# A change to a kernel

A Trainium2 kernel in raw Bass. Each change is traced through the code before it is run; then its result is given, and at the end why.

## The inputs

From the reference program:

~~~python
D_MODEL = 1024
BATCH = 1
SEQ = 512
DEPTH = 2
GRID_W = 64
CTX_LEN = 256
D_MIX = D_MODEL
D_RWKV = D_MIX // 4
RWKV_HEAD_DIM = 64
RWKV_HEADS = D_RWKV // RWKV_HEAD_DIM
DECAY_LORA = 64
ICL_LORA = 64
D_CONV = D_MIX // 4
CONV_WIDTH = 3
D_ATTN = D_MIX // 2
DIFF_HEAD_DIM = 64
DIFF_V_DIM = 2 * DIFF_HEAD_DIM
DIFF_HEADS = D_ATTN // DIFF_V_DIM
Q_BLOCK = 128
ROPE_THETA = 10000.0
ROPE_AXIS_DIM = DIFF_HEAD_DIM // 2
NORM_EPS = 1e-6
RWKV_GN_EPS = 64e-5
IN_SPLITS = (D_RWKV, D_RWKV, D_RWKV, DECAY_LORA, DECAY_LORA, ICL_LORA, ICL_LORA, D_RWKV,
             D_CONV, D_CONV, D_CONV, D_CONV,
             D_ATTN, D_ATTN, D_ATTN, D_ATTN)
D_IN = 4 * D_RWKV + 2 * DECAY_LORA + 2 * ICL_LORA + 4 * D_CONV + 4 * D_ATTN
CHUNK = 64
N_LEFT_CHUNKS = 8
BAND = (N_LEFT_CHUNKS + 1) * CHUNK
HEAD_DIM = 64
N_HEADS_A = 8
N_HEADS_B = 8
A_W = N_HEADS_A * HEAD_DIM
B_W = N_HEADS_B * HEAD_DIM
MIX_W = A_W + B_W
REL_CLIP = 256
LRU_WIDTH = D_MODEL
LRU_BLOCKS = 4
CONV_WIDTH_2 = 4
def setup_inputs(seed=0):
    out = dict(first_inputs(seed))
    for name, value in second_inputs(seed + 1).items():
        if name != "x":
            out[name + "_2"] = value
    return out
def setup_inputs(seed=0):
    import zlib
    import numpy as np
    out = dict(_drawn_inputs(seed))
    spreads = {}
    factors = {'rwkv_w_up': 5.761,
     'rwkv_ln_g': 3.906,
     'rwkv_ln_b': 30.235,
     'diff_subln_g': 2.734,
     'rg_b_a_2': 58.555,
     'rg_b_i_2': 27.394}
    for name, (base, spread) in spreads.items():
        noise = np.random.default_rng([zlib.crc32(name.encode()), seed]).standard_normal(out[name].shape)
        drawn = base * np.exp(spread * noise) if base else spread * noise
        out[name] = __import__('jax').numpy.asarray(drawn.astype(out[name].dtype))
    for name, factor in factors.items():
        out[name] = (out[name] * factor).astype(out[name].dtype)
    return out
~~~

## The kernel

This version passes the check below. Parts that the changes do not touch are left out, as marked.

~~~python
import itertools
import math
from contextlib import ExitStack
import numpy as np
import concourse.bass as bass
from concourse import mybir
ALU = mybir.AluOpType
ACT = mybir.ActivationFunctionType
AXX = mybir.AxisListType.X
F32 = mybir.dt.float32
F32R = mybir.dt.float32r
P = 128
# ... lines 13 to 15 left out
TOK = SEQ + CTX
# ... lines 17 to 32 left out
    at, out = start, {}
# ... lines 34 to 39 left out
def constant_columns():
    cols, parts = {}, []
    def put(name, a):
        cols[name] = (sum(p.shape[1] for p in parts), a.shape[1])
# ... lines 44 to 53 left out
        before = t[:, None] < s[None, :] if d == 0 else t[:, None] > s[None, :]
# ... lines 55 to 73 left out
    return cols, np.concatenate(parts, 1)
CONST_AT, _CONST = constant_columns()
NCONST = _CONST.shape[1]
def build_program(nc, t, out):
    with ExitStack() as ctx:
# ... lines 79 to 105 left out
        def arena(name, shape, dt=F32, off=0):
            size = int(np.prod(shape[1:])) * 4
            assert off + size <= arena_size, (name, off + size, arena_size)
            return place(name, shape, dt, at=at_a + off)
# ... lines 110 to 113 left out
        K1 = 1024
# ... lines 115 to 120 left out
        PW = [ctx.enter_context(nc.psum_tensor(f"PW{i}", [P, 1024], F32)) for i in range(4)]
# ... lines 122 to 129 left out
        class Signal:
            def __init__(self, name, total):
                self.sem, self.base = S(name), totals.get(name, 0)
                totals[name] = self.base + total
            def at(self, n):
                return self.base + n
# ... lines 136 to 170 left out
        def sp_stage(sp, st):
            def do(i, last):
                for u, (v, k0, kb, c0, cstep, o, first, fin) in enumerate(st["body"]):
                    g = i * st["U"] + (st["g0"] + u)
                    wait_pos(sp, S("w_split"), g - 1)
                    sp.dma_start(wraw[:, u % 2, 0:kb, :], v[:, k0:k0 + kb, bass.ds(i * cstep + c0, P)]) \
                        .then_inc(S(f"w_landed{u % 2}"), 16)
            run_turns(sp, st, do)
        def hi_part(act, i, st, u, desc):
# ... lines 180 to 184 left out
            act.activation(whi[:, slot, 0:kb, :], wraw[:, slot, 0:kb, :], ACT.Copy).then_inc(S("w_hi"), 1)
        def lo_part(dve, i, st, u, desc):
# ... lines 187 to 190 left out
            dve.tensor_tensor(wlo[:, slot, 0:kb, :], wraw[:, slot, 0:kb, :], whi[:, slot, 0:kb, :].bitcast(F32),
                              ALU.subtract).then_inc(S("w_split"), 1)
        def in_spare(st, i, u):
            return "spare" in st and isinstance(i, int) and i == 1 and u == 0
        def split_and_evac(eng, which, part, st):
            def do(i, last):
                if "tail" in st and last:
                    st["tail"][which](eng, st)
                    return
                for u, desc in enumerate(st["body"]):
# ... lines 201 to 205 left out
                    if "beside" in st and which in st["beside"]:
                        st["beside"][which](eng, i * st["U"] + u)
                    o = desc[5]
                    if desc[7] and st["outs"][o][0] == which:
# ... lines 210 to 216 left out
                    if desc[7] and which == "dve" and "after" in st:
                        st["after"](eng, i, o)
                    if desc[7] and which == "act" and "after_act" in st:
                        st["after_act"](eng, i, o)
            run_turns(eng, st, do)
            if which == "dve" and "after_dve" in st:
                st["after_dve"](eng)
        def pe_ramp(pe, st, ramp, accs, rhs, n):
# ... lines 225 to 231 left out
            for k in range(8):
                pe.wait_ge(ramp.rounded.sem, ramp.rounded.at(k + 1))
# ... lines 234 to 243 left out
        def pe_stage(pe, st):
            def do(i, last):
# ... lines 246 to 248 left out
                if "ramp" in st and isinstance(i, int) and i == 0:
                    for _ in pe_ramp(pe, st, st["ramp"], [PW[o][:, 0:st["ntok"]] for o in range(2)], st["rhs"], st["ntok"]):
                        pass
                    return
                for u, (v, k0, kb, c0, cstep, o, first, fin) in enumerate(st["body"]):
# ... lines 254 to 281 left out
        class Dense:
            def __init__(self, name, units, rhs, ready=None, split_next=True, first=None, spare=None):
# ... lines 284 to 293 left out
                self.full = Signal("seg_full", sum(not s[4] for s in self.segs))
                self.free = [Signal(f"seg_free{b}", (n + 1 - b) // 2) for b in range(2)]
# ... lines 296 to 312 left out
            def pe_two_parts(self, e):
# ... lines 314 to 331 left out
                for _ in range(self.chunks(0) + self.chunks(1) - 8):
                    yield
            def pe_ramp(self, e):
# ... lines 335 to 348 left out
                for _ in range(self.chunks(0) + self.chunks(1) - 8):
                    yield
            def evacuated(self, u, j=0):
                i = self.where[u, j]
                return self.free[i % 2].sem, self.free[i % 2].at(i // 2 + 1)
# ... lines 354 to 412 left out
        def spin(e, i, count):
            for _ in range(count):
# ... lines 415 to 418 left out
        def to(dest, func=ACT.Copy, ntok=None):
# ... lines 420 to 455 left out
        def sp_rows(sp):
            def rows(i, at, ap, n):
                sp.dma_start(VR[at:at + n, i, :], ap).then_inc(S("vec_rows"), 16)
                n_rows[0] += 16
            for l in range(DEPTH):
                r = LROW
                one = lambda name, a: rows(l, r[name], a.rearrange("(k p) -> k p", p=P), a.shape[0] // P)
# ... lines 463 to 475 left out
            rows(2, b["rg_conv_w"], t["rg_conv_w_2"][0, :, 0].rearrange("j (k p) -> (j k) p", p=P), 32)
            rows(2, b["rg_conv_b"], t["rg_conv_b_2"][0].rearrange("(k p) -> k p", p=P), 8)
            rows(2, b["b_a"], t["rg_b_a_2"][0].rearrange("j (k p) -> (j k) p", p=P), 8)
            rows(2, b["b_i"], t["rg_b_i_2"][0].rearrange("j (k p) -> (j k) p", p=P), 8)
            rows(2, b["lam"], t["rg_lambda_2"][0].rearrange("(k p) -> k p", p=P), 8)
            for n, key in (("mix_pre", "norm_mix_pre_2"), ("mix_post", "norm_mix_post_2"),
                           ("ffn_pre", "norm_ffn_pre_2"), ("ffn_post", "norm_ffn_post_2")):
                rows(2, b[n], t[key].rearrange("l (k p) -> (l k) p", p=P), 16)
# ... lines 484 to 496 left out
        rooted, low_done = Signal("pre_rounded", NB), Signal("pre_low", NB)
# ... lines 498 to 515 left out
        def act_mod_rows(act, i):
# ... lines 517 to 519 left out
            act.activation(mrow[:, i % 2, :], bank(4 + i % 2), ACT.Copy).then_inc(S("mod_rows"), 1)
# ... lines 521 to 577 left out
        def dve_inputs(dve):
# ... lines 579 to 613 left out
            def low(b):
                dve.wait_ge(rooted.sem, rooted.at(b + 1))
                dve.tensor_tensor(hlo[:, b, :], htmp[:, b % 2, :], hhi[:, b, :].bitcast(F32), ALU.subtract) \
# ... lines 617 to 630 left out
        def dve_lambdas(dve):
            dve.wait_ge(S("lam_exps"), 1)
            for l in range(DEPTH):
                init = 0.8 - 0.6 * math.exp(-0.3 * l)
                dve.tensor_tensor(sm[:, 8 + l:9 + l], sm[:, 4 + 2 * l + 1:4 + 2 * l + 2],
                                  sm[:, 4 + 2 * l:4 + 2 * l + 1], ALU.subtract)
                dve.drain()
                dve.tensor_scalar(sm[:, 8 + l:9 + l], sm[:, 8 + l:9 + l], init, None, ALU.subtract)
# ... lines 639 to 664 left out
        def act_inputs(act):
# ... lines 666 to 691 left out
            def rounded(b):
                act.wait_ge(S("h_scaled"), b + 1)
                act.activation(hhi[:, b, :], htmp[:, b % 2, :], ACT.Copy).then_inc(rooted.sem, 1)
            for b in range(2):
                rounded(b)
            for i in range(2, 4):
                act_mod_rows(act, i)
            for b in range(2, NB):
                rounded(b)
# ... lines 701 to 713 left out
        def stream_phase(*sts, before=(), pe=None, dve=None, act=None):
# ... lines 715 to 717 left out
            def engine(which, stage, after):
                def run(e):
                    for part in before:
                        if which in part:
                            part[which](e)
# ... lines 723 to 736 left out
        def squares_beside(name, m, place_at, make_stage):
            ring = place_at(f"msq_{name}", [P, 2, TOK], 0)
            total = place_at(f"msum_{name}", [P, TOK], 6 * K1)
            added, squared = Signal("squares_added", NB - 1), Signal("squares_made", NB)
            def ev(eng, i, o, acc):
# ... lines 742 to 744 left out
                eng.activation(ring[:, o, 0:w], acc, ACT.Square).then_inc(squared.sem, 1)
                d = m[:, bass.ds(i * 2 + o, 1), 0:w].rearrange("p a n -> p (a n)")
                return eng.activation(d, acc, ACT.Copy)
            st = make_stage(ev)
            def add(eng, i, o):
# ... lines 750 to 753 left out
                eng.tensor_tensor(total[:, 0:w], total[:, 0:w], ring[:, o, 0:w], ALU.add)
# ... lines 755 to 761 left out
            def all_but_last(e):
# ... lines 763 to 765 left out
                if "summed" in st:
                    e.wait_ge(squared.sem, squared.at(NB))
                    e.matmul(PW[2][:, 0:SEQ], ones, ring[:, 1, 0:SEQ], start=False, stop=True).then_inc(st["summed"].sem, 1)
            st["after_pe"] = all_but_last
            st["squares"] = ring, total, added
            st["squared"] = squared
            return st, ring[:, 1, :], dict(dve=zero, act=table)
# ... lines 773 to 776 left out
        def post_norm(name, m, last, ntok, gcol):
            segs = SEGS[ntok]
            _, root, rstd, tmp = norm_buffers("post" + name)
            summed, rooted, xnew = (Signal(f"post_{n_}", c) for n_, c in (("summed", 1), ("rooted", 1), ("x", NB)))
# ... lines 781 to 803 left out
        class Edge:
            CUT = ((0, SEQ), (SEQ, TOK))
            def __init__(self, name, m, gpost, gpre, shift):
# ... lines 807 to 809 left out
                self.multiplied, self.ctx_squared, self.ctx_added = (
                    Signal("edge_multiplied", 2), Signal("squares_made", 2), Signal("squares_added", 1))
                self.branch_squared = stages[-1]["squared"]
                self.summed1, self.rooted1, self.xnew = (Signal(f"post_{n_}", c) for n_, c in (
                    ("summed", 2), ("rooted", 2), ("x", 2 * NB)))
                self.made, self.summed, self.rooted, self.scaled, self.rounded, self.low = (
                    Signal(f"pre_{n_}", c) for n_, c in (("squares", 2 * NB), ("summed", 2 * NB), ("rooted", 2),
                                                         ("scaled", 2 * NB), ("rounded", 2 * NB), ("low", 2 * NB)))
            def squares(self, n):
                return self.branch_squared.sem, self.branch_squared.at(NB - 2 + n)
            def pe_tail(self, e, st):
                i, (rhi, rlo) = st["iters"] - 1, st["rhs"]
                ring, total, added = st["squares"]
# ... lines 823 to 851 left out
            def act_tail(self, a, st):
                i = st["iters"] - 1
                ring, total, added = st["squares"]
                def out(u, s):
                    s0, s1 = self.CUT[s]
                    a.activation(ring[:, u, s0:s1], PW[u][:, s0:s1], ACT.Square).then_inc(self.branch_squared.sem, 1)
                    return a.activation(self.m[:, 2 * i + u, s0:s1], PW[u][:, s0:s1], ACT.Copy)
# ... lines 859 to 877 left out
            def dve_tail(self, v, st):
                i = st["iters"] - 1
                ring, total, added = st["squares"]
                def add(s, signal):
                    s0, s1 = self.CUT[s]
                    v.wait_ge(*self.squares(2 * s + 1))
                    v.tensor_tensor(total[:, s0:s1], total[:, s0:s1], ring[:, 0, s0:s1], ALU.add)
# ... lines 885 to 929 left out
            def act_round(self, a, s, b):
                s0, s1 = self.CUT[s]
                a.wait_ge(self.scaled.sem, self.scaled.at(NB * s + b + 1))
                a.activation(hhi[:, b, s0:s1], self.tmp[:, b % 2, s0:s1], ACT.Identity, bias=self.shift(b, s)) \
                 .then_inc(self.rounded.sem, 1)
            def dve_low(self, v, s, b):
                s0, s1 = self.CUT[s]
                v.wait_ge(self.rounded.sem, self.rounded.at(NB * s + b + 1))
                v.scalar_tensor_tensor(out=hlo[:, b, s0:s1], in0=self.tmp[:, b % 2, s0:s1], scalar=self.shift(b, s),
                                       in1=hhi[:, b, s0:s1].bitcast(F32), op0=ALU.add, op1=ALU.subtract).then_inc(self.low.sem, 1)
            def ready(self, k):
                return self.low.sem, self.low.at(k + 1)
            def first(self, k):
                return self.rounded.sem, self.rounded.at(k + 1)
# ... lines 944 to 947 left out
            def act(self, a, st):
# ... lines 949 to 955 left out
                a.activation(self.spare[0], wraw[:, 0], ACT.Copy).then_inc(S("w_hi"), 1)
                self.act_root1(a, 1)
            def dve(self, v, st):
                for _ in self.lat:
# ... lines 960 to 968 left out
                v.tensor_tensor(self.spare[1], wraw[:, 0], self.spare[0].bitcast(F32), ALU.subtract).then_inc(S("w_split"), 1)
        def pre_norm(name, ntok, gcol, shift, xnew=None, into=None):
# ... lines 971 to 974 left out
            made, summed, rooted, scaled, rounded, low_done = (
                Signal(f"pre_{n_}", c) for n_, c in (("squares", NB), ("summed", NB), ("rooted", 1),
                                                     ("scaled", NB), ("rounded", NB), ("low", NB)))
            def act(a):
# ... lines 979 to 988 left out
                for b in range(NB):
# ... lines 990 to 992 left out
                    ins.then_inc(rounded.sem, 1)
# ... lines 994 to 1000 left out
            def dve(v):
                def low(b):
                    v.wait_ge(rounded.sem, rounded.at(b + 1))
                    for s, (s0, s1) in enumerate(segs):
                        ins = v.scalar_tensor_tensor(out=to_lo[:, b, s0:s1], in0=tmp[:, b % 2, s0:s1], scalar=shift(b, s),
                                                     in1=to_hi[:, b, s0:s1].bitcast(F32), op0=ALU.add, op1=ALU.subtract)
# ... lines 1007 to 1019 left out
        class Ramp:
            def __init__(self, name, m, gpost, gpre, into):
# ... lines 1022 to 1027 left out
                (self.summed1, self.rooted1, self.xnew, self.squared, self.summed,
                 self.rounded, self.low, self.rooted) = (Signal(n_, c) for n_, c in (
# ... lines 1030 to 1046 left out
            def act(self, a, st):
                a.wait_ge(self.summed1.sem, self.summed1.at(1))
                inverse_root(a, self.root1, self.work, self.halves(PW[2][:, 0:SEQ]), D, epsc[:, 0:1]).then_inc(self.rooted1.sem, 1)
                for b in range(NB):
                    a.wait_ge(self.xnew.sem, self.xnew.at(b + 1))
                    a.activation(self.into[0][:, b, 0:SEQ], xT[:, b, 0:SEQ], ACT.Identity, scale=self.gpre(b)) \
                     .then_inc(self.rounded.sem, 1)
# ... lines 1054 to 1056 left out
                if "spare" in st:
                    a.wait_ge(S("w_landed0"), (st["g0"] // 2 + 1) * 16 + 16)
                    a.activation(st["spare"][0][:], wraw[:, 0], ACT.Copy).then_inc(S("w_hi"), 1)
                a.wait_ge(self.summed.sem, self.summed.at(NB))
                inverse_root(a, self.rstd, self.work, self.halves(PW[3][:, 0:SEQ]), D, epsc[:, 0:1]).then_inc(self.rooted.sem, 1)
            def dve(self, v, st):
# ... lines 1063 to 1073 left out
                if "spare" in st:
                    v.wait_ge(S("w_hi"), st["g0"] + 3)
                    v.tensor_tensor(st["spare"][1][:], wraw[:, 0], st["spare"][0][:].bitcast(F32), ALU.subtract).then_inc(S("w_split"), 1)
                v.wait_ge(self.rooted.sem, self.rooted.at(1))
            def dve_low(self, v, b):
                v.wait_ge(self.rounded.sem, self.rounded.at(b + 1))
                v.scalar_tensor_tensor(out=self.into[1][:, b, 0:SEQ], in0=xT[:, b, 0:SEQ], scalar=self.gpre(b),
                                       in1=self.into[0][:, b, 0:SEQ].bitcast(F32), op0=ALU.mult, op1=ALU.subtract) \
# ... lines 1082 to 1084 left out
        def split_mix(ntok):
            hr, low_done = Signal("mix_rounded", NB), Signal("mix_low", NB)
            def act(a):
                for b in range(NB):
                    a.activation(hhi[:, b, 0:ntok], mix[:, b, 0:ntok], ACT.Copy).then_inc(hr.sem, 1)
            def dve(v):
                for b in range(NB):
                    v.wait_ge(hr.sem, hr.at(b + 1))
                    v.tensor_tensor(hlo[:, b, 0:ntok], mix[:, b, 0:ntok], hhi[:, b, 0:ntok].bitcast(F32),
                                    ALU.subtract).then_inc(low_done.sem, 1)
            return dict(act=act, dve=dve, ready=lambda k: (low_done.sem, low_done.at(k + 1)))
        def conv_mixer(l, full, before, late=None):
# ... lines 1097 to 1104 left out
            units = [dict(w=kview(t["w_in"][l]), k0=0, kb=8, col=C_CONV + P * j, segs=SEGS[n],
                          evac=put(j, ACT.Silu if j >= 6 else ACT.Copy)) for hp in range(2) for j in (2 + hp, 4 + hp, hp, 6 + hp)]
            dense = Dense(f"conv{l}", units, (hhi, hlo), ready=before[-1]["ready"] if late else edge.ready,
                          **({} if late else dict(first=edge.first, spare=edge.spare)))
            def evacuated(v, i):
                for j in range(len(units[i]["segs"])):
                    v.wait_ge(*dense.evacuated(i, j))
            def dve_conv(v, hp):
                evacuated(v, 4 * hp)
                evacuated(v, 4 * hp + 1)
# ... lines 1115 to 1126 left out
            def dve_gated(v, hp):
                evacuated(v, 4 * hp + 2)
                v.tensor_tensor(y[:, 0:n], y[:, 0:n], cb[:, hp, 0:n], ALU.mult)
                v.drain()
                evacuated(v, 4 * hp + 3)
# ... lines 1132 to 1144 left out
            for i in range(8):
                for c in range(dense.chunks(i)):
# ... lines 1147 to 1153 left out
                    if late and c == 10:
                        order.append(("rows", MFIRST + i))
# ... lines 1156 to 1163 left out
            def pe_program(e):
# ... lines 1165 to 1170 left out
                for name, i in order:
                    if name == "unit":
                        next(units_, None)
                    elif name == "rows":
# ... lines 1175 to 1179 left out
            def act_program(a):
# ... lines 1181 to 1186 left out
                for name, i in order:
                    if name == "unit":
                        next(units_, None)
                    elif name == "rows":
# ... lines 1191 to 1231 left out
        def attention(l, full):
            n = TOK if full else SEQ
            w = kview(t["w_in"][l])
            q, k, vch, vtok = (arena(f"a{n_}{l}", [P, 2, TOK], off=6 * j * K1) for j, n_ in enumerate("qkvt"))
            z = arena(f"az{l}", [P, 4, TOK], off=24 * K1)
            pr = arena(f"apr{l}", [P, 2, 2, TOK], off=36 * K1)
            AT = arena(f"aAT{l}", [P, NT, 512], off=48 * K1)
# ... lines 1239 to 1244 stand in the diff
            HS = 6 if full else 4
            steps = [(h, qt) for h in range(4) for qt in range(HS)]
            ns = len(steps)
            def keys(i):
                return (SEQ, 2) if steps[i][1] >= 4 else (0, NT)
            def put(dest, h):
                return lambda a, s0, s1, acc: a.activation(dest[:, h, s0:s1], acc, ACT.Copy)
            def ringed(dest, h, sig, count):
                def ev(a, s0, s1, acc):
                    if h >= 2 and s0 == 0:
                        a.wait_ge(sig.sem, sig.at(count))
                    return a.activation(dest[:, h % 2, s0:s1], acc, ACT.Copy)
# ... lines 1257 to 1259 left out
            sc_, mx, ex, cb_, tr, at, vt, vk, pv, osq, osum, ort, omix, roped = (
                Signal(f"attn_{nm}", c) for nm, c in (
                    ("scores", 2 * ns), ("max", 2 * ns), ("exps", 2 * ns), ("combined", ns), ("turned", ns2),
                    ("AT", ns2), ("vturn", 8), ("vtok", 8), ("out", nf), ("out_read", nf), ("sums", nf), ("root", nf),
                    ("normed", nf), ("roped", 8)))
            units = []
            for h in range(4):
                for j, (dest, c0, m) in enumerate(((q, C_AQ, n), (k, C_AK, TOK), (vch, C_AV, TOK))):
                    ev = ringed(dest, h, *((sc_, 2 * HS * (h - 1)), (sc_, 2 * HS * (h - 1)), (vt, 2 * (h - 1)))[j])
                    units.append(dict(w=w, k0=0, kb=8, col=c0 + P * h, segs=SEGS[m], evac=ev))
# ... lines 1270 to 1272 left out
            def evacuated(e, u):
                for j in range(len(units[u]["segs"])):
                    e.wait_ge(*dense.evacuated(u, j))
            def final_of(h, is_ctx):
                return 2 * h + is_ctx if full else h
            def turns_before(i):
                return sum(1 if steps[x][1] >= 4 else 2 for x in range(i))
            def pe_scores(e, i):
# ... lines 1281 to 1296 stand in the diff
                nk = keys(i)[1]
                return (range(0, min(4, nk)), range(4, nk))[half]
            def pe_turn(e, i, half):
                kts = part(i, half)
                if not kts:
                    return
                e.wait_ge(cb_.sem, cb_.at(i + 1))
# ... lines 1304 to 1309 left out
            def pe_vturn(e, h, half):
                if half == 0:
                    evacuated(e, 3 * h + 2)
# ... lines 1313 to 1338 left out
            def act_exps(a, i):
# ... lines 1340 to 1342 left out
                for j in range(2):
                    a.wait_ge(mx.sem, mx.at(2 * i + j + 1))
                    a.activation(pr[:, i % 2, j, 0:nk * P], Sc[j][:, 0:nk * P], ACT.Exp, scale=scale,
                                 bias=st[:, 2 + j:3 + j], accum_out=st[:, 4 + j:5 + j]).then_inc(ex.sem, 1)
            def act_at(a, i, half):
                h, qt = steps[i]
# ... lines 1349 to 1352 left out
                if qt in (0, 4) and half == 0 and h:
                    a.wait_ge(pv.sem, pv.at(final_of(h - 1, qt == 4) + 1))
                A, qq = (ATc, qt - 4) if qt >= 4 else (AT, qt)
                m = len(kts)
                a.activation(A[:, kts[0]:kts[0] + m, qq * P:(qq + 1) * P],
                             bank(6)[:, 0:m * P].rearrange("p (a b) -> p a b", b=P), ACT.Copy).then_inc(at.sem, 1)
            def act_vtok(a, h, half):
# ... lines 1360 to 1362 left out
                c0, c1 = ((0, 512), (512, TOK))[half]
                a.activation(vtok[:, h % 2, c0:c1], bank(7)[:, 0:c1 - c0], ACT.Copy).then_inc(vk.sem, 1)
            def act_out(a, h, is_ctx):
# ... lines 1366 to 1370 left out
                a.activation(osb[:, 0, 0:w], bank(7)[:, 0:w], ACT.Copy)
# ... lines 1372 to 1377 left out
            def dve_max(v, i):
                w = keys(i)[1] * P
                for j in range(2):
                    v.wait_ge(sc_.sem, sc_.at(2 * i + j + 1))
                    v.reduce_max(st[:, j:j + 1], Sc[j][:, 0:w], AXX)
# ... lines 1383 to 1402 left out
            def dve_rope(v, h, which):
                x = (q, k)[which][:, h % 2, 0:SEQ]
                v.wait_ge(*dense.evacuated(3 * h + which))
                v.stream_shuffle(rot[:, 0, :], x, [j ^ 16 for j in range(32)])
                v.tensor_tensor(rot[:, 1, :], x, cc("cos"), ALU.mult)
                v.drain()
                v.tensor_tensor(rot[:, 0, :], rot[:, 0, :], cc("sin"), ALU.mult)
# ... lines 1410 to 1415 stand in the diff
                    return {5: [("values", h, 0)], 0: [("sums", h - 1, 0)], 1: [("values", h - 1, 1)],
                            2: [("sums", h - 1, 1)], 3: [("vturn", h, 0)], 4: [("vturn", h, 1)]}[x]
                return {1: [("values", h - 1, 0)], 2: [("sums", h - 1, 0)], 3: [("vturn", h, 0), ("vturn", h, 1)],
                        0: []}[x]
            def real(job):
                return 0 <= job[1] < 4
            per_slot = [0] * (ns + 4)
            at_chunk = {}
            done = sum(dense.chunks(u) for u in range(3))
            lead = done
            for h in range(4):
                nxt = range(3 * (h + 1), 3 * (h + 2)) if h < 3 else range(12, 16)
                total = sum(dense.chunks(u) for u in nxt)
                for x in range(HS):
                    per_slot[HS * h + x] = total * (x + 1) // HS - total * x // HS
            c = 0
# ... lines 1432 to 1437 stand in the diff
                nonlocal c
                for _ in range(m):
                    order.append(("unit", c, 0))
                    if c in at_chunk:
                        order.append(at_chunk[c])
                    c += 1
            chunks(lead - 3)
# ... lines 1445 to 1468 left out
                    elif name == "sums":
                        pe_sums(e, i, x)
                    elif name == "vturn":
                        pe_vturn(e, i, x)
            def act_program(a):
                a.preload_act_table_set("natural_log_exp_and_others")
                units_ = dense.act(a)
# ... lines 1476 to 1481 stand in the diff
                        if i < ns:
                            act_exps(a, i)
                    elif name == "second":
                        if 1 <= i <= ns:
                            act_at(a, i - 1, 1)
                    elif name == "values":
                        act_out(a, i, x)
                    elif name == "sums":
                        act_root(a, i, x)
                    elif name == "vturn":
                        act_vtok(a, i, x)
            def dve_program(v):
                units_ = dense.dve(v)
                for name, i, x in order:
                    if name == "unit":
# ... lines 1497 to 1502 stand in the diff
                        if i < ns:
                            dve_combine(v, i)
                    elif name == "sums":
                        dve_normed(v, i, x)
            phase("attention", sp=dense.sp, pe=pe_program, act=act_program, dve=dve_program)
            silu, gated = Signal("attn_silu", 4), Signal("attn_gated", 1)
            def act_gate(a):
                for h in range(4):
                    evacuated(a, 12 + h)
# ... lines 1512 to 1518 left out
        def rwkv(l, full, gates):
# ... lines 1520 to 1557 left out
            lnorm, s_wup, s_vtok, s_vturn = (Signal("kk_squares", 2), Signal("lora_weights", 32), Signal("rwkv_v_tokens", NT),
                                             Signal("rwkv_v_turned", NT))
            s_kksum, s_kkmax, s_bonus, s_bonsum = (Signal("kk_summed", 2), Signal("kk_bounded", 2), Signal("bonus_terms", 1),
                                                   Signal("bonus_summed", 2))
            s_kkroot = Signal("kk_root", 1)
            up, sigmoids = Signal("lora_up", 4), Signal("lora_sigmoids", 8)
            scl_ka = sm[:, 40:44]
            w_in_k = kview(w_in)
            def put(dest, o, func=ACT.Copy):
# ... lines 1567 to 1571 left out
            stream_units = [dict(w=w_in_k, k0=0, kb=8, col=c0 + P * o, segs=SEGS[m], evac=put(dest, o, func if o == 0 or dest is z else ACT.Copy))
                     for dest, c0, m, func in ((lora, C_LORA, TOK, ACT.Tanh), (k, C_K, TOK, ACT.Copy), (v_, C_V, TOK, ACT.Copy),
                                               (r, C_R, n, ACT.Copy), (z, C_Z, n, ACT.Silu)) for o in range(2)]
            dense = Dense(f"rwkv{l}", stream_units, (hhi, hlo), split_next=False)
            def evacuated(e, u):
                for j in range(len(stream_units[u]["segs"])):
                    e.wait_ge(*dense.evacuated(u, j))
            def pe_up(e, kind, hp):
                if kind == 0 and hp == 0:
                    e.wait_ge(s_wup.sem, s_wup.at(32))
                if hp == 0:
                    evacuated(e, kind)
# ... lines 1584 to 1599 left out
            def dve_scan_decays(v, hp):
                for d in range(2):
                    v.wait_ge(sigmoids.sem, sigmoids.at(2 * hp + d + 1))
                    way = slice(None, None, -1 if d else 1)
                    sums = cum[:, d, hp].rearrange("p c b -> p (c b)")[:, way]
                    v.tensor_tensor_scan(sums, cc("reset"), sums, 0.0, ALU.mult, ALU.add)
            def dve_squares(v):
                for hp in range(2):
                    evacuated(v, 2 + hp)
# ... lines 1609 to 1634 left out
            def pe_vturn(e, T):
                if T == 0:
                    evacuated(e, 4)
                    evacuated(e, 5)
# ... lines 1639 to 1658 left out
            def dve_bonus(v):
                v.tensor_tensor(bon[:, :, 0:n], keys[0][:, :, 0:n], keys[1][:, :, 0:n], ALU.add)
                v.drain()
                for hp in range(2):
                    evacuated(v, 6 + hp)
# ... lines 1664 to 1729 left out
            def count(name, n):
                return Signal(f"rw_{name}", n * NBATCH)
# ... lines 1732 to 1739 left out
            QT_out = Signal("rw_QT_out", NBATCH - first_y)
            owned, chain, y_added = (count(n_, m_) for n_, m_ in (("owned", 1), ("chain", 2), ("y_added", 1)))
            state = Signal("rw_state", 2 * NBATCH - 1)
            def wait(e, sig, per, j, n):
                e.wait_ge(sig.sem, sig.at(per * j + n))
            def tiles(j):
                return [slice(order[d][j] * P, order[d][j] * P + P) for d in range(2)]
# ... lines 1747 to 1766 left out
            def half(i):
                return slice(64 * i, 64 * i + 64)
# ... lines 1769 to 1800 left out
            def pe_scores(e, j, i):
# ... lines 1802 to 1809 left out
                else:
                    evacuated(e, 9)
# ... lines 1812 to 1950 left out
            def act_U(a, j, lv):
# ... lines 1952 to 1957 left out
                a.activation(UT[:].rearrange("p (d r) b -> p d r b", d=2), both_banks(2), ACT.Copy).then_inc(U_out.sem, 1)
            def act_turned(a, j, i):
                out = (ab_out, kw_out)[i]
                wait(a, (turned_ab, turned_kw)[i], 1, j, 1)
                for b, dst in ((0, AW[j % 2][:, :, i, :]), (1, (MB[j % 2][:, :, 2, :], MK[j % 2][:, :, 0, :])[i])):
                    a.activation(dst, bank(b).rearrange("p (g b) -> p g b", b=CH), ACT.Copy).then_inc(out.sem, 1)
# ... lines 1964 to 1970 left out
            def act_G(a, j):
# ... lines 1972 to 1974 left out
                a.activation(G[:].rearrange("p (g i) b -> p i g b", i=2), gq_part(0), ACT.Copy).then_inc(G_out.sem, 1)
# ... lines 1976 to 2068 left out
            def slot(s):
                c, b, a, f = s - 2, s - 1, s + 1, s + 2
                begun = ("decays", "r_decays", "keys", "ends", "Lb")
                instead = [("w0", 0, 0), ("split", 2, 0), ("split", 3, 0), ("split", 4, 0)] if s == LAST else []
# ... lines 2073 to 2103 left out
            def act_scan(a):
                arena2_free(a)
                a.preload_act_table_set("natural_log_exp_and_others")
                for name, j, lv in program:
# ... lines 2108 to 2125 left out
                    elif name == "split":
# ... lines 2127 to 2129 left out
            def dve_scan(v):
# ... lines 2131 to 2133 left out
                for name, j, lv in program:
# ... lines 2135 to 2160 left out
                    elif name == "split" and j < 4:
# ... lines 2162 to 2180 left out
            NG = len(groups)
            sum_bank = [4, 5, 6] if full else [4, 6]
            ro, rd, ra, centred, gate_made = (Signal(n_, c) for n_, c in (
                ("readout_sums", 2 * NG), ("readout_terms", NG), ("readout_root", NG), ("kk_squares", NG), ("kk_root", 1)))
            rounded, low_done, y_done = Signal("mix_rounded", 6 + NG), Signal("mix_low", 4 + NG), Signal("readout_y", NG)
            low_by_pool = Signal("mix_low_pool", 2)
# ... lines 2187 to 2196 left out
            def pool_gate(g):
                for o in (8, 9):
                    evacuated(g, o)
# ... lines 2200 to 2207 left out
            def pool_low(g, b):
                g.wait_ge(rounded.sem, rounded.at(b - 1))
                g.tensor_tensor(hlo[:, b, 0:n], mix[:, b, 0:n], hhi[:, b, 0:n].bitcast(F32), ALU.subtract) \
# ... lines 2211 to 2253 left out
            def act_high(a, b):
                if b == 7:
                    wait(a, QT_out, 1, LAST - first_y, 1)
                a.activation(hhi[:, b, 0:n], mix[:, b, 0:n], ACT.Copy).then_inc(rounded.sem, 1)
            def act_high_y(a, g):
                a.wait_ge(y_done.sem, y_done.at(g + 1))
                a.activation(of(hhi[:, 0:2, :], g), of(y, g), ACT.Copy).then_inc(rounded.sem, 1)
# ... lines 2261 to 2280 left out
            def dve_low(v, b):
                v.wait_ge(rounded.sem, rounded.at(b - 1))
                v.tensor_tensor(hlo[:, b, 0:n], mix[:, b, 0:n], hhi[:, b, 0:n].bitcast(F32), ALU.subtract).then_inc(low_done.sem, 1)
            def dve_low_y(v, g):
                v.wait_ge(rounded.sem, rounded.at(7 + g))
                v.tensor_tensor(of(hlo[:, 0:2, :], g), of(y, g), of(hhi[:, 0:2, :].bitcast(F32), g), ALU.subtract) \
# ... lines 2287 to 2342 left out
        before = []
# ... lines 2344 to 2368 left out
        def attn2(m, last, gpost):
# ... lines 2370 to 2385 left out
            Sc = [PW[1][:, :].rearrange("p (h n) -> p h n", h=2), PW[2][:, :].rearrange("p (h n) -> p h n", h=2)]
# ... lines 2387 to 2408 left out
            def evacuated(o):
                return S(f"evac_done{o % 2}"), o0 // 2 + o // 2 + 1
            def pe_units(e):
                for half, _ in enumerate(pe_ramp(e, st, ramp, (bank(0), bank(1)), h2, SEQ)):
# ... lines 2413 to 2415 left out
                for u, (v, k0, kb, c0, cstep, o, first, fin) in enumerate(body):
# ... lines 2417 to 2454 left out
            def rows(h):
                return slice(64 * h, 64 * h + 64)
            def pe_score(e, i):
                tr, qt, N = i // 4, i % 4, width(i)
                if qt == 0:
                    e.wait_ge(*evacuated(3 * tr))
                    e.wait_ge(*evacuated(3 * tr + 1))
                if i >= 2:
                    e.wait_ge(sg["clear"], i - 1)
                for h in range(2):
                    ins = e.matmul(Sc[i % 2][:, h, 0:N], q[rows(h), tr % 2, qt * P:(qt + 1) * P],
                                   k[rows(h), tr % 2, 0:N], start=True, stop=True)
# ... lines 2467 to 2474 left out
            def pe_vturn(e, tr):
                e.wait_ge(*evacuated(3 * tr + 2))
# ... lines 2477 to 2481 left out
            def pe_values(e, tr):
                e.wait_ge(sg["AT"], 8 * tr + 8)
                e.wait_ge(sg["vtok"], min(tr + 2, TR))
                for kt in range(4):
                    for h in range(2):
                        ins = e.matmul(bank(7)[rows(h), kt * P:SEQ], vtok[:, tr % 2, kt * P + 64 * h:kt * P + 64 * h + 64],
# ... lines 2488 to 2502 left out
            def act_logs(a, i, between):
                N = width(i)
# ... lines 2505 to 2508 left out
                a.activation(Li, Sc[i % 2][:, :, 0:N], ACT.Abs, scale=scale)
# ... lines 2510 to 2514 left out
            def act_exps_b(a, i):
                N = width(i)
# ... lines 2517 to 2520 left out
            def act_exps_a(a, i):
                N = width(i)
# ... lines 2523 to 2527 left out
            def act_at(a, i, h):
                qt, N = i % 4, width(i)
                if qt == 0 and h == 0 and i:
                    a.wait_ge(sg["pv"], i // 4)
                a.wait_ge(sg["turn"], 2 * i + h + 1)
                a.activation(AT[:, h, 0:qt + 1, qt * P:(qt + 1) * P], bank(6)[:, 0:N].rearrange("p (a b) -> p a b", b=P),
                             ACT.Copy).then_inc(sg["AT"], 1)
            def act_vtok(a, tr):
# ... lines 2536 to 2538 left out
                a.activation(vtok[:, tr % 2, :], bank(7), ACT.Copy).then_inc(sg["vtok"], 1)
            def act_out(a, tr):
                a.wait_ge(sg["pv"], tr + 1)
                a.activation(mhi[:, block_of(tr), :], bank(7), ACT.Copy).then_inc(sg["mixhi"], 1)
# ... lines 2543 to 2562 left out
            def dve_first(v, i):
                N, p2 = width(i), 2 * (i // 8)
                v.wait_ge(sg["score"], i + 1)
                if kind(i) == "A":
# ... lines 2567 to 2571 left out
                    v.scalar_tensor_tensor(out=Wi, in0=Sc[i % 2][:, :, 0:N], scalar=scale,
# ... lines 2573 to 2579 left out
                else:
# ... lines 2581 to 2583 left out
                    v.tensor_scalar(C[:, :, 0:N], Sc[i % 2][:, :, 0:N], -scale, 0.0, ALU.mult, ALU.min) \
# ... lines 2585 to 2589 left out
            def dve_scan(v, i):
                N = width(i)
# ... lines 2592 to 2595 left out
                for h in range(2):
                    v.tensor_tensor_scan(C[:, h, N - 1::-1], C[:, h, N - 1::-1], Li[:, h, N - 1::-1], 0.0,
                                         ALU.add, ALU.subtract)
                v.drain()
                v.scalar_tensor_tensor(out=C[:, :, 0:N], in0=Sc[i % 2][:, :, 0:N], scalar=scale, in1=C[:, :, 0:N],
                                       op0=ALU.mult, op1=ALU.add).then_inc(sg["soft"], 1)
                v.drain().then_inc(sg["clear"], 1)
            def dve_prob(v, i):
                N = width(i)
# ... lines 2605 to 2614 left out
            def dve_out(v, tr):
                v.wait_ge(sg["mixhi"], tr + 1)
                b = block_of(tr)
                v.tensor_tensor(mlo[:, b, :], bank(7), mhi[:, b, :].bitcast(F32), ALU.subtract).then_inc(sg["out"], 1)
# ... lines 2619 to 2629 left out
            def pe_begin(e, u, tr):
                nxt = stages[stages.index(st) + 1]
                b = block_of(tr)
                if tr == 0:
                    e.wait_ge(S("w_split"), nxt["g0"] + u + 1)
                    e.wait_ge(*evacuated(nu - 2 + u))
# ... lines 2636 to 2690 left out
            def sp_units(sp):
                for u, (v, k0, kb, c0, cstep, o, first, fin) in enumerate(body):
# ... lines 2693 to 2698 left out
                    sp.dma_start(wraw[:, u % 2, 0:kb, :], v[:, k0:k0 + kb, c0:c0 + P]).then_inc(S(f"w_landed{u % 2}"), 16)
# ... lines 2700 to 2759 left out
        def recurrent(m, last, gpost):
# ... lines 2761 to 2783 left out
            def evacuated(o):
                return S(f"evac_done{o % 2}"), o0 // 2 + o // 2 + 1
# ... lines 2786 to 2825 left out
            def dve_conv(v, pair):
                for b in (2 * pair, 2 * pair + 1):
                    v.wait_ge(*evacuated(b))
# ... lines 2829 to 2866 left out
            def dve_logs(v, b):
                v.wait_ge(lns, b + 1)
                v.tensor_tensor(TH[:, b, :], xr[:, b, :], TH[:, b, :], ALU.subtract).then_inc(lnd, 1)
# ... lines 2870 to 2877 left out
            def act_gelu(a, b):
                a.wait_ge(*evacuated(8 + b))
# ... lines 2880 to 2884 left out
            def act_mixhi(a, b):
                a.wait_ge(gp, b + 1)
                a.activation(mhi[:, b, :], TH[:, b, :], ACT.Copy).then_inc(mh, 1)
            def dve_mixlo(v, b):
                v.wait_ge(mh, b + 1)
                v.tensor_tensor(mlo[:, b, :], TH[:, b, :], mhi[:, b, :].bitcast(F32), ALU.subtract).then_inc(ml, 1)
# ... lines 2891 to 2968 left out
        stream_phase(st, before=[attn_part, dict(zero, begun=attn_begun)])
# ... lines 2970 to 2974 left out
        stream_phase(st, before=[rg_part, dict(zero, ready=rg_ready)])
# ... lines 2976 to 2979 left out
        _, lroot, lrstd, _ = norm_buffers("last")
# ... lines 2981 to 2997 left out
        def act_out(a):
            a.wait_ge(o_summed.sem, o_summed.at(1))
            inverse_root(a, lrstd[:, 0:SEQ], lroot[:, 0:SEQ], PW[2][:, 0:SEQ], D, epsc[:, 0:1]).then_inc(o_rooted.sem, 1)
            for T in range(4):
                a.wait_ge(o_turned.sem, o_turned.at(T + 1))
                a.activation(otok[:, T, 0:512], PW[T][:, 0:512], ACT.Copy).then_inc(o_rows.sem, 1)
            for T in (0, 2):
                a.wait_ge(o_turned.sem, o_turned.at(T + 5))
                a.activation(otok[:, T, 512:D], PW[T][:, 512:D], ACT.Copy).then_inc(o_rows.sem, 1)
# ... lines 3007 to 3030 left out
        def _(sp):
# ... lines 3032 to 3035 left out
        def _(pool):
# ... lines 3037 to 3040 left out
        def _(pe):
            run(pe, "pe")
        @block.scalar
        def _(act):
            run(act, "act")
        @block.vector
        def _(dve):
# ... lines 3048 to 3053 left out
def kernel(**inputs):
# ... lines 3055 to 3062 left out
    _, table = constant_columns()
# ... lines 3064 to 3069 left out
~~~

## The check

Each version is built for the chip and then run in the instruction-level simulator with its race detector on. The run must end, and the outputs must be finite and agree with the reference within bounds. A version can fail by a data race, a semaphore race, a deadlock, NaN or inf, wrong values, a read of memory that it has not written, or a refusal by the build. The simulator fills memory that was never written with NaN and refuses most reads of bytes that still belong to an earlier tile. The race detector takes semaphore waits and drains, with what follows from them, as order. Queue order serves between TensorE's matmuls and transposes, except in the row-tile case below; on another engine it does not order a compute instruction's write after an earlier compute instruction's read, whatever the distance. It also counts as data races, when nothing orders them, two engines on one PSUM bank and 32-partition quadrant, reads included; two matmuls from different row tiles of one tiling mode into one bank and quadrant; and two Pool instructions in which different Q7 cores both read or both write the same 16 partitions, the cores being counted from each operand's start partition. A wait on an engine's compute instruction covers its earlier compute instructions. Most reads of SBUF or PSUM bytes last written under another tensor's name are refused, padding included.

## Change 1, to the kernel above

~~~diff
--- before.py
+++ after.py
@@ -1239,6 +1239,10 @@
             ATc = arena(f"aATc{l}", [P, 2, 256], off=60 * K1)
             rot = arena(f"arot{l}", [P, 2, SEQ], off=62 * K1)
             osb = place(f"aosb{l}", [P, 3, 512], at=at_mix)
+            rounded = [[arena(f"ahi{l}_{j}_{ring}", [P, TOK], F32R, off=((24, 27), (66, 69))[ring][j] * K1) for ring in range(2)]
+                       for j in range(2)]
+            rest = [arena(f"alo{l}_{j}", [P, 2, TOK], F32R, off=6 * j * K1) for j in range(2)]
+            qk_rounded, qk_split = Signal("attn_rounded", 8), Signal("attn_split", 8)
             st = sm[:, 16:32]
             scale = 64 ** -0.5
             Sc = [PW[1], PW[2]]
@@ -1281,16 +1285,18 @@
                 h, qt = steps[i]
                 c0, nk = keys(i)
                 if qt == 0:
-                    e.wait_ge(roped.sem, roped.at(2 * h + 2))
-                    evacuated(e, 3 * h)
-                    evacuated(e, 3 * h + 1)
+                    e.wait_ge(qk_split.sem, qk_split.at(2 * h + 2))
                 if i:
                     e.wait_ge(ex.sem, ex.at(2 * i))
                 for s0 in range(0, nk * P, 512):
                     s1 = min(nk * P, s0 + 512)
                     for j in range(2):
-                        ins = e.matmul(Sc[j][:, s0:s1], q[64 * j:64 * j + 64, h % 2, qt * P:(qt + 1) * P],
-                                       k[64 * j:64 * j + 64, h % 2, c0 + s0:c0 + s1], start=True, stop=True)
+                        rows, cols, keys_ = slice(64 * j, 64 * j + 64), slice(qt * P, (qt + 1) * P), slice(c0 + s0, c0 + s1)
+                        qhi, qlo = rounded[0][h % 2][rows, cols], rest[0][rows, h % 2, cols]
+                        khi, klo = rounded[1][h % 2][rows, keys_], rest[1][rows, h % 2, keys_]
+                        e.matmul(Sc[j][:, s0:s1], qhi, khi, start=True, stop=False)
+                        e.matmul(Sc[j][:, s0:s1], qhi, klo, start=False, stop=False)
+                        ins = e.matmul(Sc[j][:, s0:s1], qlo, khi, start=False, stop=True)
                         if s1 == nk * P:
                             ins.then_inc(sc_.sem, 1)
             def part(i, half):
@@ -1410,6 +1416,17 @@
                 v.drain()
                 v.tensor_tensor(x, rot[:, 0, :], rot[:, 1, :], ALU.add)
                 v.drain().then_inc(roped.sem, 1)
+            def act_round_qk(a, h, which):
+                w = (n, TOK)[which]
+                a.wait_ge(roped.sem, roped.at(2 * h + which + 1))
+                evacuated(a, 3 * h + which)
+                a.activation(rounded[which][h % 2][:, 0:w], (q, k)[which][:, h % 2, 0:w], ACT.Copy).then_inc(qk_rounded.sem, 1)
+            def dve_split_qk(v, h, which):
+                w = (n, TOK)[which]
+                v.wait_ge(qk_rounded.sem, qk_rounded.at(2 * h + which + 1))
+                evacuated(v, 3 * h + which)
+                v.tensor_tensor(rest[which][:, h % 2, 0:w], (q, k)[which][:, h % 2, 0:w],
+                                rounded[which][h % 2][:, 0:w].bitcast(F32), ALU.subtract).then_inc(qk_split.sem, 1)
             def after_slot(s):
                 h, x = s // HS, s % HS
                 if full:
@@ -1432,6 +1449,7 @@
             for u in range(12):
                 if u % 3 < 2:
                     at_chunk[c + 9 if u else 9] = ("rope", u // 3, u % 3)
+                    at_chunk[c + 13 if u else 13] = ("split", u // 3, u % 3)
                 c += dense.chunks(u)
             order, c = [], 0
             def chunks(m):
@@ -1476,6 +1494,8 @@
                 for name, i, x in order:
                     if name == "unit":
                         next(units_, None)
+                    elif name == "split":
+                        act_round_qk(a, i, x)
                     elif name == "first":
                         if 1 <= i <= ns:
                             act_at(a, i - 1, 0)
@@ -1497,6 +1517,8 @@
                         next(units_, None)
                     elif name == "rope":
                         dve_rope(v, i, x)
+                    elif name == "split":
+                        dve_split_qk(v, i, x)
                     elif name == "scores":
                         dve_max(v, i)
                     elif name == "first":
~~~

### Trace

1. The diff, hunk by hunk.
 - Hunk 1 adds four F32R tensors `rounded[j][ring]` of 768 columns (offsets 24K, 27K, 66K, 69K), two F32R tensors `rest[j]` at 0 and 6K, and the signals "attn_rounded" and "attn_split", 8 each.
 - Hunk 2 replaces three waits of `pe_scores` with one on `qk_split`, and turns one matmul into three accumulating ones into `Sc[j]`.
 - Hunk 3 adds `act_round_qk` and `dve_split_qk`.
 - Hunk 4 puts a ("split", h, which) job at chunk c+13.
 - Hunks 5 and 6 dispatch that job on ACT and DVE.

2. Arena map in bytes. TOK is 768 and NT is 6. `q` is 0–6K, `k` 6–12K, `vch` 12–18K, `vtok` 18–24K, `z` 24–36K (4 rows of 3K), `pr` 36–48K, `AT` 48–60K, `ATc` 60–62K, `rot` 62–66K. `rounded[0][0]` covers 24–27K and `rounded[1][0]` covers 27–30K, which are `z[:, 0]` and `z[:, 1]`. Ring 1 covers 66–72K, above everything in this mixer. `rest[0]` lies exactly on `q`, `rest[1]` exactly on `k`. The assert needs `arena_size` of at least 72K; that line is left out. The reuse of `z`, `q` and `k` bytes limits the request to 6K of new ground.

3. Is the in-place subtraction safe? `dve_split_qk` reads `q[:, h % 2, 0:w]` and writes `rest[0][:, h % 2, 0:w]`, the same addresses element for element. The reader of the old bytes on ACT, `act_round_qk`, is finished because DVE waits `qk_rounded` at 2h+which+1. Rope on DVE wrote `x` and ended with `v.drain().then_inc(roped.sem, 1)`, so the DVE read after write is drained. Context columns 512–767 come from the ACT evacuation, and both functions wait `evacuated(..., 3 * h + which)` over every segment. Closed.

4. Are names respected? PE reads `rest` and `rounded` only, each written under that name over 0:w. With `full` false, `w` for q is 512 and the score columns stop at qt 3, so 512 suffices; k has 768 and keys reach 768. For head 2 the evacuation writes `q[:, 0]` again under `q` before rope and the split read it. Closed.

5. Reuse of a ring slot, head 2 over head 0. `ringed` makes ACT wait `sc_` at 2*HS*(h-1), that is 12 for `full`: all scores of head 0. PE's first score of head 0 waited `qk_split` at 2, which followed DVE's subtraction, which followed ACT's rounding. So ACT's wait covers the matmul reads of `rest` and `rounded`, DVE's reads, and ACT's own old read. `act_round_qk` comes later on the same ACT queue, behind that wait. For head 3 the count is 24, covering heads 0 and 1. Closed by `a.wait_ge(sig.sem, sig.at(count))`.

6. Can a `z` evacuation overwrite ring 0 while head 2 still reads it? `put(z, ...)` has no wait of its own. Units 12–15 are spread over the slots of head 3. With `lead - 3` chunks ahead, the first z chunk comes inside slot HS*3 at the earliest, and its evacuation some eight chunks later. ACT has by then run `act_exps` for head 2's last step (i=17), which waits `mx` at 36; DVE raised that after `sc_` at 36, so every score of head 2 has completed. Head 3 uses ring 1 at 66K. The full `z` data is then written under `z` before the gate reads it. Closed.

7. Removed waits in `pe_scores`: `roped` and the two `evacuated`. `qk_split` at 2h+2 follows the k split, which waited on `qk_rounded` 2h+2; ACT had waited `roped` 2h+2 and both evacuations. All are implied.

8. Matmuls. For each j the three go to `Sc[j][:, s0:s1]` with start True, False, False; s0 is 0 or 512, one bank each. PW[1] and PW[2] are distinct, so rows 0–63 and 64–127 never meet in one bank. The Trainium skill's PSUM page says a `first_mm` clears only its own bank and quadrants, so the j=1 start does not disturb j=0. The increment stays on the third matmul, hence 2 per step as before. Operands are all F32R, 64 rows, at most 512 moving columns. Products hi·hi, hi·lo and lo·hi leave only the lo·lo term out, which is tiny.

9. Could ACT block on its own later evacuation? At chunk c+13 ACT waits for all segments of the unit, and those evacuations are its own. The first segment is awaited by rope at c+9, which fits 8 chunks plus slack. The second segment, 256 columns, must have been evacuated within 14 calls of the generator. If it takes 4 chunks, a unit has 12 and the job stands two after its last index, as rope does after index 7. If it took 8 chunks, ACT would hang on itself at the first k. `Dense.chunks` is left out. The conv job at `c == 10` shows some unit longer than 10 and does not separate the two. The offset 13 itself matches 12 chunks.

10. Other cycles. With 12 chunks per unit, k of head 0 splits at 25, before chunk 33 where the first scores job stands; for a later head likewise 25 into its 36. ACT's `roped` wait has its rope four chunks earlier on DVE, and DVE's `qk_rounded` wait has its rounding at the same place in `order`. Keys c+9 and c+13 never coincide, since the next rope is at c+17 or later. PE's branches ignore "split", as ACT's ignored "rope".

11. Semaphores. Each signal has one producer engine in order, q then k, 8 increments over four heads. Two more names enter the semaphore set; many names are already shared across stages, and the Trainium skill gives 256 per core. The count cannot be formed from the printed lines.

12. Weighing. Every new read has a closing wait. The riskiest access is the `z` evacuation over `rounded[...][0]`, closed by the `mx` wait of the previous head's last exps. What remains open rests on left-out lines: the chunk count behind c+13 (a hang), the arena bound and the semaphore count (a refusal). The forecast is that the version passes.

Verdict before the run: it passes the check (chance of passing: 71 in 100).

### Result

The version passed the check.

## Why change 1 passed

A near version failed with a data race:

~~~text
RaceCondition: Single-core race (core 0)
READ(aq0_82) without proper synchronization with prior op WRITE(aq0_82) which is Activation instruction #83, but this READ is only synchronized with Activation instructions through #82.
Prior Instruction I-13948 : ACT Activation wait:S[w_used]>=9 out=[dt.float32@aq0_82_set+512:[[1536, 128], [1, 256]]] in=[dt.float32@PW0_set+512:[[1024, 128], [1, 256]], 0, 1, 0] func=ActivationFunctionType.Copy  update:S[seg_free1]++1
[cut]
~~~

From that version to this one:

~~~diff
--- before.py
+++ after.py
@@ -1420,8 +1420,10 @@
                 w = (n, TOK)[which]
                 a.wait_ge(roped.sem, roped.at(2 * h + which + 1))
+                evacuated(a, 3 * h + which)
                 a.activation(rounded[which][h % 2][:, 0:w], (q, k)[which][:, h % 2, 0:w], ACT.Copy).then_inc(qk_rounded.sem, 1)
             def dve_split_qk(v, h, which):
                 w = (n, TOK)[which]
                 v.wait_ge(qk_rounded.sem, qk_rounded.at(2 * h + which + 1))
+                evacuated(v, 3 * h + which)
                 v.tensor_tensor(rest[which][:, h % 2, 0:w], (q, k)[which][:, h % 2, 0:w],
                                 rounded[which][h % 2][:, 0:w].bitcast(F32), ALU.subtract).then_inc(qk_split.sem, 1)
~~~

The weak place is the context part of `q` and `k`. `act_round_qk` reads columns 0:w, and in the layer of the message w reaches 768. Its wait on `roped` leads back to `v.wait_ge(*dense.evacuated(3 * h + which))`, which names segment 0 only, because rope touches only 0:SEQ.

Columns 512 to 767 are written by a second ACT evacuation. The message names it: I-13948 writes 256 columns at offset 512 of aq0_82 and increments seg_free1. The read was synchronized only through Activation #82, one short of this #83.

The reader is cut from the message. It is likely the ACT rounding: a DVE read behind `qk_rounded` would be covered, since a wait on an engine's compute instruction covers its earlier compute instructions. So ACT's place behind its own write was not taken as order, a rule shown by the message together with the check's statement that waits and drains make order.

`evacuated(a, 3 * h + which)` closes it by waiting for every segment. The matching DVE line looks redundant behind `qk_rounded`, likely; a version with only one of the two was not run.

The Trainium skill's VectorE page measures stale same-engine reads, including a ScalarE accumulator used as the next operand. Whether this pair would go stale on a chip was not run.

The trace in hindsight. Step 3 decided it: it saw that the context columns come from the ACT evacuation and named the `evacuated` wait over every segment. It did not say that ACT needs this wait against its own write.

Step 9 is false in "ACT would hang on itself at the first k". In the layer of the message `q` too has a 256-column second segment. At 8 chunks each, that unit would have 16, while the first `q` job follows 14 calls, so the hang would come at the first `q`.

The chunk count, the arena bound and the semaphore count rested on left-out lines; the pass settles all three for this build and simulator. Step 6 rested on the unseen order within a slot.

To carry over. When a new instruction reads a whole tile that its own engine wrote in segments, check that its waits or an explicit drain reach the last segment's write, and not only the segment an intermediate engine waited for.
